# RWKV chunk products regrouped by scan direction, with per-direction readiness waits on the tensor engine

A Trainium2 kernel in raw Bass, reviewed for correctness before it was run.

## The reference

~~~python
import math
import jax, jax.numpy as jnp
from jax import lax
import numpy as np
D_MODEL = 1024
BATCH = 1
SEQ = 128
DEPTH = 2
DEC_BATCH = 1
DEC_SEQ = 256
PAST_LEN = 128
GRID_W = 64
D_MIX = D_MODEL
ATT_WIDTH = D_MIX // 4
SSD_WIDTH = 3 * D_MIX // 8
RWKV_WIDTH = D_MIX - ATT_WIDTH - SSD_WIDTH
SSD_HEAD_DIM = 64
SSD_HEADS = SSD_WIDTH // SSD_HEAD_DIM
SSD_GROUPS = 2
SSD_STATE = 64
SSD_CONV = 5
SSD_CHUNK = 128
SSD_CONV_DIM = SSD_WIDTH + 2 * SSD_GROUPS * SSD_STATE
RWKV_HEAD_DIM = 64
RWKV_HEADS = RWKV_WIDTH // RWKV_HEAD_DIM
DECAY_LORA = 64
AAA_LORA = 64
GATE_LORA = 128
RWKV_GN_EPS = 64e-5
ATT_V_DIM = 64
ATT_HEADS = ATT_WIDTH // ATT_V_DIM
ATT_QK_DIM = ATT_V_DIM // 2
ATT_Q_BLOCK = 128
ROPE_BASE = 10000.0
N_GROUPS = 4
EXPERTS_PER_GROUP = 4
N_EXPERTS = N_GROUPS * EXPERTS_PER_GROUP
EXPERT_HIDDEN = D_MODEL // 4
NORM_EPS = 1e-6
IN_WIDTHS = (SSD_CONV_DIM, SSD_WIDTH, 2 * SSD_HEADS,
             RWKV_WIDTH, RWKV_WIDTH, RWKV_WIDTH, DECAY_LORA, AAA_LORA, GATE_LORA,
             ATT_HEADS * 2 * ATT_QK_DIM, ATT_HEADS * 2 * ATT_QK_DIM, ATT_HEADS * ATT_V_DIM)
N_IN = sum(IN_WIDTHS)
IN_SPLITS = tuple(sum(IN_WIDTHS[:i + 1]) for i in range(len(IN_WIDTHS) - 1))
kernel_name = 'hybrid_ssd_rwkv7_diffattn_hmoe_prefix_dit_step'
F32 = jnp.float32
def rmsnorm(x, g, eps=NORM_EPS):
    xf = x.astype(F32)
    y = xf * lax.rsqrt(jnp.mean(xf * xf, axis=-1, keepdims=True) + eps)
    return (y * g.astype(F32)).astype(x.dtype)
def dwconv_centred(x, w, b):
    K = w.shape[0]
    y = lax.conv_general_dilated(x, w[:, None, :].astype(x.dtype), window_strides=(1,),
                                 padding=[(K // 2, K // 2)],
                                 dimension_numbers=('NWC', 'WIO', 'NWC'),
                                 feature_group_count=x.shape[-1])
    return y + b
def segsum(a):
    T = a.shape[-1]
    ae = jnp.broadcast_to(a[..., :, None], a.shape + (T,))
    ae = jnp.where(jnp.tril(jnp.ones((T, T), bool), -1), ae, 0.0)
    ss = jnp.cumsum(ae, axis=-2)
    return jnp.where(jnp.tril(jnp.ones((T, T), bool), 0), ss, -jnp.inf)
def ssd_scan(X, dA, Bh, Ch, init):
    b, s, h, p = X.shape
    n = Bh.shape[-1]
    q = SSD_CHUNK if s % SSD_CHUNK == 0 else s
    c = s // q
    dt = X.dtype
    Xc = X.reshape(b, c, q, h, p)
    Bc = Bh.reshape(b, c, q, h, n)
    Cc = Ch.reshape(b, c, q, h, n)
    A = jnp.transpose(dA.astype(F32).reshape(b, c, q, h), (0, 3, 1, 2))
    A_cs = jnp.cumsum(A, axis=-1)
    L = jnp.exp(segsum(A)).astype(dt)
    y_diag = jnp.einsum('bclhn,bcshn,bhcls,bcshp->bclhp', Cc, Bc, L, Xc)
    decay_states = jnp.exp(A_cs[..., -1:] - A_cs).astype(dt)
    states = jnp.einsum('bclhn,bhcl,bclhp->bchpn', Bc, decay_states, Xc)
    states = jnp.concatenate([init.astype(dt)[:, None], states], axis=1)
    chunk_tot = jnp.pad(A_cs[..., -1], ((0, 0), (0, 0), (1, 0)))
    decay_chunk = jnp.exp(segsum(chunk_tot)).astype(dt)
    new_states = jnp.einsum('bhzc,bchpn->bzhpn', decay_chunk, states)
    states, final = new_states[:, :-1], new_states[:, -1]
    y_off = jnp.einsum('bclhn,bchpn,bhcl->bclhp', Cc, states, jnp.exp(A_cs).astype(dt))
    return (y_diag + y_off).reshape(b, s, h, p), final
def ssd_branch(xbc, z, dt_raw, lp, init):
    xbc = jax.nn.silu(dwconv_centred(xbc, lp['ssd_conv_w'], lp['ssd_conv_b']))
    xs, bm, cm = jnp.split(xbc, [SSD_WIDTH, SSD_WIDTH + SSD_GROUPS * SSD_STATE], axis=-1)
    b, s, _ = xs.shape
    rep = SSD_HEADS // SSD_GROUPS
    xh = xs.reshape(b, s, SSD_HEADS, SSD_HEAD_DIM)
    bh = jnp.repeat(bm.reshape(b, s, SSD_GROUPS, SSD_STATE), rep, axis=2)
    ch = jnp.repeat(cm.reshape(b, s, SSD_GROUPS, SSD_STATE), rep, axis=2)
    dt = jax.nn.softplus(dt_raw.reshape(b, s, 2, SSD_HEADS) + lp['ssd_dt_bias'])
    a = -jnp.exp(lp['ssd_a_log'])
    rev = lambda t: jnp.flip(t, axis=1)
    y_f, s_f = ssd_scan(xh * dt[:, :, 0, :, None], dt[:, :, 0] * a[0], bh, ch, init[:, 0])
    y_b, s_b = ssd_scan(rev(xh * dt[:, :, 1, :, None]), rev(dt[:, :, 1] * a[1]), rev(bh), rev(ch), init[:, 1])
    y = y_f + rev(y_b) + lp['ssd_d'][:, None] * xh
    y = y.reshape(b, s, SSD_WIDTH) * jax.nn.silu(z)
    return rmsnorm(y, lp['ssd_norm_g']), jnp.stack([s_f, s_b], axis=1)
def rwkv_scan(r, w, k, v, kk, kka, s0, reverse):
    dt = s0.dtype
    xs = tuple(jnp.moveaxis(t.astype(dt), 1, 0) for t in (r, w, k, v, kk, kka))
    def step(S, inp):
        r_t, w_t, k_t, v_t, kk_t, kka_t = inp
        sa = jnp.einsum('bhvk,bhk->bhv', S, kk_t)
        S = (S * w_t[:, :, None, :] - sa[..., None] * kka_t[:, :, None, :]
             + v_t[..., None] * k_t[:, :, None, :])
        return S, jnp.einsum('bhvk,bhk->bhv', S, r_t)
    s_final, ys = lax.scan(step, s0, xs, reverse=reverse)
    return jnp.moveaxis(ys, 0, 1), s_final
def rwkv_branch(r, k, v, xw, xa, xg, lp, init):
    b, s, _ = r.shape
    heads = lambda t: t.reshape(b, s, RWKV_HEADS, RWKV_HEAD_DIM)
    g = jax.nn.sigmoid(xg) @ lp['rwkv_g2']
    kk = heads(k * lp['rwkv_kk']).astype(F32)
    kk = (kk * lax.rsqrt(jnp.maximum(jnp.sum(kk * kk, axis=-1, keepdims=True), 1e-24))).astype(k.dtype)
    tw = jnp.tanh(xw)
    ys, finals = [], []
    for d in range(2):
        wl = lp['rwkv_w0'][d] + tw @ lp['rwkv_w2'][d]
        decay = jnp.exp(-jnp.exp(-jax.nn.softplus(-wl) - 0.5))
        a = jax.nn.sigmoid(lp['rwkv_a0'][d] + xa @ lp['rwkv_a2'][d])
        kd = k * (1.0 + (a - 1.0) * lp['rwkv_ka'])
        y, sf = rwkv_scan(heads(r), heads(decay), heads(kd), heads(v), kk, kk * heads(a),
                          init[:, d], reverse=(d == 1))
        ys.append(y)
        finals.append(sf)
    yf = (ys[0] + ys[1]).astype(F32)
    mu = jnp.mean(yf, axis=-1, keepdims=True)
    var = jnp.mean(jnp.square(yf - mu), axis=-1, keepdims=True)
    yn = ((yf - mu) * lax.rsqrt(var + RWKV_GN_EPS)).reshape(b, s, RWKV_WIDTH)
    yn = (yn * lp['rwkv_ln_g'].astype(F32) + lp['rwkv_ln_b'].astype(F32)).astype(r.dtype)
    bonus = jnp.sum(heads(r) * heads(k) * lp['rwkv_rk'], axis=-1, keepdims=True) * heads(v)
    y = (yn + bonus.reshape(b, s, RWKV_WIDTH)) * g
    return y, jnp.stack(finals, axis=1)
def rope_1d(x, pos):
    half = x.shape[-1] // 2
    inv = ROPE_BASE ** (-jnp.arange(half, dtype=F32) / half)
    ang = pos[:, None] * inv[None, :]
    cos = jnp.cos(ang)[None, :, None, None, :].astype(x.dtype)
    sin = jnp.sin(ang)[None, :, None, None, :].astype(x.dtype)
    x1, x2 = x[..., :half], x[..., half:]
    return jnp.concatenate([x1 * cos - x2 * sin, x1 * sin + x2 * cos], axis=-1)
def rope_2d(x, row, col):
    half = x.shape[-1] // 2
    return jnp.concatenate([rope_1d(x[..., :half], row), rope_1d(x[..., half:], col)], axis=-1)
def grid_positions(n_tokens):
    rows = n_tokens // GRID_W
    row = jnp.repeat(jnp.arange(rows, dtype=F32), GRID_W)
    col = jnp.tile(jnp.arange(GRID_W, dtype=F32), rows)
    return row, col
def diff_attend(q, k, v, lam):
    b, s, h, m, d = q.shape
    blk = ATT_Q_BLOCK if s % ATT_Q_BLOCK == 0 else s
    nb = s // blk
    scale = d ** -0.5
    qb = jnp.moveaxis(q.reshape(b, nb, blk, h, m, d), 1, 0)
    def one(qblk):
        sc = jnp.einsum('bqhmd,bkhmd->bhmqk', qblk, k).astype(F32) * scale
        pr = jax.nn.softmax(sc, axis=-1)
        wgt = (pr[:, :, 0] - lam * pr[:, :, 1]).astype(v.dtype)
        return jnp.einsum('bhqk,bkhd->bqhd', wgt, v)
    o = lax.map(one, qb)
    return jnp.moveaxis(o, 0, 1).reshape(b, s, h, v.shape[-1])
def diff_attn_branch(q, k, v, lp, layer, pos, ctx_k, ctx_v):
    b, s, _ = q.shape
    q = rmsnorm(q.reshape(b, s, ATT_HEADS, 2, ATT_QK_DIM), lp['att_qnorm_g'])
    k = rmsnorm(k.reshape(b, s, ATT_HEADS, 2, ATT_QK_DIM), lp['att_knorm_g'])
    v = v.reshape(b, s, ATT_HEADS, ATT_V_DIM)
    if pos is not None:
        q = rope_2d(q, pos[0], pos[1])
        k = rope_2d(k, pos[0], pos[1])
    if ctx_k is None:
        k_all, v_all = k, v
    else:
        k_all = jnp.concatenate([ctx_k.astype(k.dtype), k], axis=1)
        v_all = jnp.concatenate([ctx_v.astype(v.dtype), v], axis=1)
    lam_init = 0.8 - 0.6 * math.exp(-0.3 * layer)
    lv = lp['att_lambda'].astype(F32)
    lam = jnp.exp(jnp.sum(lv[0] * lv[1])) - jnp.exp(jnp.sum(lv[2] * lv[3])) + lam_init
    o = diff_attend(q, k_all, v_all, lam)
    o = rmsnorm(o, lp['att_onorm_g']) * (1.0 - lam_init)
    return o.reshape(b, s, ATT_WIDTH), k, v
def hier_moe(x, lp):
    b, s, d = x.shape
    t = x.reshape(b * s, d)
    gp = jax.nn.softmax((t @ lp['moe_wg'] + lp['moe_bg']).astype(F32), axis=-1)
    g_val, g_idx = lax.top_k(gp, 1)
    el = (t @ lp['moe_we'] + lp['moe_be']).astype(F32).reshape(-1, N_GROUPS, EXPERTS_PER_GROUP)
    el = jnp.take_along_axis(el, g_idx[:, :, None], axis=1)[:, 0]
    e_val, e_idx = lax.top_k(jax.nn.softmax(el, axis=-1), 2)
    e_val = e_val / jnp.sum(e_val, axis=-1, keepdims=True)
    eid = g_idx * EXPERTS_PER_GROUP + e_idx
    gate = jnp.sum(jax.nn.one_hot(eid, N_EXPERTS, dtype=F32) * (g_val * e_val)[..., None], axis=1).astype(x.dtype)
    hid = jax.nn.silu(jnp.einsum('td,edf->tef', t, lp['moe_w1'])) * jnp.einsum('td,edf->tef', t, lp['moe_w3'])
    y = jnp.einsum('tef,efd->td', hid * gate[:, :, None], lp['moe_w2'])
    return y.reshape(b, s, d)
def trunk_layer(x, cond, lp, layer, pos, ssd_init, rwkv_init, ctx_k, ctx_v):
    mod = (jax.nn.silu(cond) @ lp['ada_w'] + lp['ada_b']).reshape(-1, 1, 6 * D_MODEL)
    sh1, sc1, g1, sh2, sc2, g2 = jnp.split(mod, 6, axis=-1)
    h = rmsnorm(x, lp['norm1_g']) * (1.0 + sc1) + sh1
    (xbc, z, dt_raw, r, k, v, xw, xa, xg, qa, ka, va) = jnp.split(h @ lp['w_in'], IN_SPLITS, axis=-1)
    y_ssd, st_ssd = ssd_branch(xbc, z, dt_raw, lp, ssd_init)
    y_rwkv, st_rwkv = rwkv_branch(r, k, v, xw, xa, xg, lp, rwkv_init)
    y_att, k_att, v_att = diff_attn_branch(qa, ka, va, lp, layer, pos, ctx_k, ctx_v)
    x = x + g1 * (jnp.concatenate([y_ssd, y_rwkv, y_att], axis=-1) @ lp['w_out'])
    h = rmsnorm(x, lp['norm2_g']) * (1.0 + sc2) + sh2
    x = x + g2 * hier_moe(h, lp)
    return x, k_att, v_att, st_ssd, st_rwkv
def setup_inputs(seed: int = 0) -> dict:
    key = jax.random.key(seed)
    keys = iter(jax.random.split(key, 64))
    L = DEPTH
    def nrm(shape, scale):
        return jax.random.normal(next(keys), shape, F32) * scale
    dt0 = jnp.exp(jax.random.uniform(next(keys), (L, 2, SSD_HEADS), F32)
                  * (math.log(0.1) - math.log(0.001)) + math.log(0.001))
    return {
        'x_prompt': nrm((BATCH, SEQ, D_MODEL), 1.0),
        'x_sample': nrm((DEC_BATCH, DEC_SEQ, D_MODEL), 1.0),
        'c': nrm((DEC_BATCH, D_MODEL), 1.0),
        'cache_attn_k': nrm((DEC_BATCH, L, PAST_LEN, ATT_HEADS, 2, ATT_QK_DIM), 1.0),
        'cache_attn_v': nrm((DEC_BATCH, L, PAST_LEN, ATT_HEADS, ATT_V_DIM), 1.0),
        'state_ssd': nrm((DEC_BATCH, L, 2, SSD_HEADS, SSD_HEAD_DIM, SSD_STATE), 0.3),
        'state_rwkv': nrm((DEC_BATCH, L, 2, RWKV_HEADS, RWKV_HEAD_DIM, RWKV_HEAD_DIM), 0.3),
        'c_ctx': nrm((D_MODEL,), 1.0),
        'ada_w': nrm((L, D_MODEL, 6 * D_MODEL), 0.5 * D_MODEL ** -0.5),
        'ada_b': nrm((L, 6 * D_MODEL), 0.02),
        'norm1_g': 1.0 + nrm((L, D_MODEL), 0.02),
        'norm2_g': 1.0 + nrm((L, D_MODEL), 0.02),
        'w_in': nrm((L, D_MODEL, N_IN), D_MODEL ** -0.5),
        'ssd_conv_w': nrm((L, SSD_CONV, SSD_CONV_DIM), SSD_CONV ** -0.5),
        'ssd_conv_b': nrm((L, SSD_CONV_DIM), 0.02),
        'ssd_dt_bias': dt0 + jnp.log(-jnp.expm1(-dt0)),
        'ssd_a_log': jnp.log(jax.random.uniform(next(keys), (L, 2, SSD_HEADS), F32, 1.0, 16.0)),
        'ssd_d': 1.0 + nrm((L, SSD_HEADS), 0.1),
        'ssd_norm_g': 1.0 + nrm((L, SSD_WIDTH), 0.02),
        'rwkv_w0': nrm((L, 2, RWKV_WIDTH), 1.0),
        'rwkv_w2': nrm((L, 2, DECAY_LORA, RWKV_WIDTH), 0.1),
        'rwkv_a0': nrm((L, 2, RWKV_WIDTH), 0.5),
        'rwkv_a2': nrm((L, 2, AAA_LORA, RWKV_WIDTH), AAA_LORA ** -0.5),
        'rwkv_g2': nrm((L, GATE_LORA, RWKV_WIDTH), GATE_LORA ** -0.5),
        'rwkv_kk': 0.85 + nrm((L, RWKV_WIDTH), 0.05),
        'rwkv_ka': 1.0 + nrm((L, RWKV_WIDTH), 0.05),
        'rwkv_rk': nrm((L, RWKV_HEADS, RWKV_HEAD_DIM), 0.1),
        'rwkv_ln_g': 1.0 + nrm((L, RWKV_WIDTH), 0.02),
        'rwkv_ln_b': nrm((L, RWKV_WIDTH), 0.02),
        'att_qnorm_g': 1.0 + nrm((L, ATT_QK_DIM), 0.02),
        'att_knorm_g': 1.0 + nrm((L, ATT_QK_DIM), 0.02),
        'att_lambda': nrm((L, 4, ATT_QK_DIM), 0.1),
        'att_onorm_g': 1.0 + nrm((L, ATT_V_DIM), 0.02),
        'w_out': nrm((L, D_MIX, D_MODEL), D_MIX ** -0.5),
        'moe_wg': nrm((L, D_MODEL, N_GROUPS), D_MODEL ** -0.5),
        'moe_bg': nrm((L, N_GROUPS), 0.01),
        'moe_we': nrm((L, D_MODEL, N_EXPERTS), D_MODEL ** -0.5),
        'moe_be': nrm((L, N_EXPERTS), 0.01),
        'moe_w1': nrm((L, N_EXPERTS, D_MODEL, EXPERT_HIDDEN), D_MODEL ** -0.5),
        'moe_w3': nrm((L, N_EXPERTS, D_MODEL, EXPERT_HIDDEN), D_MODEL ** -0.5),
        'moe_w2': nrm((L, N_EXPERTS, EXPERT_HIDDEN, D_MODEL), EXPERT_HIDDEN ** -0.5),
    }
def reference(x_prompt, x_sample, c, cache_attn_k, cache_attn_v, state_ssd, state_rwkv, c_ctx,
              ada_w, ada_b, norm1_g, norm2_g, w_in, ssd_conv_w, ssd_conv_b, ssd_dt_bias, ssd_a_log,
              ssd_d, ssd_norm_g, rwkv_w0, rwkv_w2, rwkv_a0, rwkv_a2, rwkv_g2, rwkv_kk, rwkv_ka, rwkv_rk,
              rwkv_ln_g, rwkv_ln_b, att_qnorm_g, att_knorm_g, att_lambda, att_onorm_g, w_out,
              moe_wg, moe_bg, moe_we, moe_be, moe_w1, moe_w3, moe_w2):
    yp, ys = x_prompt, x_sample
    bp = x_prompt.shape[0]
    pos = grid_positions(x_sample.shape[1])
    new_k, new_v, new_ssd, new_rwkv = [], [], [], []
    for l in range(DEPTH):
        lp = {
            'ada_w': ada_w[l], 'ada_b': ada_b[l], 'norm1_g': norm1_g[l], 'norm2_g': norm2_g[l],
            'w_in': w_in[l], 'ssd_conv_w': ssd_conv_w[l], 'ssd_conv_b': ssd_conv_b[l],
            'ssd_dt_bias': ssd_dt_bias[l], 'ssd_a_log': ssd_a_log[l], 'ssd_d': ssd_d[l],
            'ssd_norm_g': ssd_norm_g[l], 'rwkv_w0': rwkv_w0[l], 'rwkv_w2': rwkv_w2[l],
            'rwkv_a0': rwkv_a0[l], 'rwkv_a2': rwkv_a2[l], 'rwkv_g2': rwkv_g2[l], 'rwkv_kk': rwkv_kk[l],
            'rwkv_ka': rwkv_ka[l], 'rwkv_rk': rwkv_rk[l], 'rwkv_ln_g': rwkv_ln_g[l], 'rwkv_ln_b': rwkv_ln_b[l],
            'att_qnorm_g': att_qnorm_g[l], 'att_knorm_g': att_knorm_g[l], 'att_lambda': att_lambda[l],
            'att_onorm_g': att_onorm_g[l], 'w_out': w_out[l], 'moe_wg': moe_wg[l], 'moe_bg': moe_bg[l],
            'moe_we': moe_we[l], 'moe_be': moe_be[l], 'moe_w1': moe_w1[l], 'moe_w3': moe_w3[l],
            'moe_w2': moe_w2[l],
        }
        zero_ssd = jnp.zeros((bp, 2, SSD_HEADS, SSD_HEAD_DIM, SSD_STATE), x_prompt.dtype)
        zero_rwkv = jnp.zeros((bp, 2, RWKV_HEADS, RWKV_HEAD_DIM, RWKV_HEAD_DIM), x_prompt.dtype)
        yp, k_l, v_l, s_l, r_l = trunk_layer(yp, c_ctx, lp, l, None, zero_ssd, zero_rwkv, None, None)
        new_k.append(k_l)
        new_v.append(v_l)
        new_ssd.append(s_l)
        new_rwkv.append(r_l)
        ys, _, _, _, _ = trunk_layer(ys, c, lp, l, pos, state_ssd[:, l], state_rwkv[:, l],
                                     cache_attn_k[:, l], cache_attn_v[:, l])
    return (yp, ys, jnp.stack(new_k, axis=1), jnp.stack(new_v, axis=1),
            jnp.stack(new_ssd, axis=1), jnp.stack(new_rwkv, axis=1))
_drawn_inputs = setup_inputs
def setup_inputs(seed=0):
    import zlib
    import numpy as np
    out = dict(_drawn_inputs(seed))
    spreads = {}
    factors = {'state_rwkv': 8.0,
     'norm2_g': 3.767,
     'ssd_d': 2.915,
     'ssd_norm_g': 6.606,
     'rwkv_kk': 5.114,
     'rwkv_ln_g': 8.0,
     'rwkv_ln_b': 7.581,
     'att_qnorm_g': 8.0,
     'att_lambda': 3.937,
     'att_onorm_g': 8.0,
     'moe_bg': 5.263,
     'moe_be': 6.675}
    for name, (base, spread) in spreads.items():
        noise = np.random.default_rng([zlib.crc32(name.encode()), seed]).standard_normal(out[name].shape)
        drawn = base * np.exp(spread * noise) if base else spread * noise
        out[name] = __import__('jax').numpy.asarray(drawn.astype(out[name].dtype))
    for name, factor in factors.items():
        out[name] = (out[name] * factor).astype(out[name].dtype)
    return out
~~~

## The kernel before

This version passed the check below.

Parts that the change does not touch are left out, as marked.

~~~python
import math
from contextlib import ExitStack
import numpy as np
import concourse.bass as bass
from concourse import mybir
F32 = mybir.dt.float32
BF16 = mybir.dt.bfloat16
F32R = mybir.dt.float32r
ACT = mybir.ActivationFunctionType
ALU = mybir.AluOpType
AXX = mybir.AxisListType.X
P = 128
D = 1024
KD = D // P
DEPTH = 2
CTX, LAT = 128, 256
NT = CTX + LAT
TT = NT // P
HEADS = 6
NJ = 3
N_IN = 3212
COL = dict(xbc=0, z=640, dt=1024, r=1036, k=1420, v=1804, xw=2188, xa=2252, xg=2316, qa=2444, ka=2700, va=2956)
EXPERTS, HIDDEN = 16, 256
SLOT = KD * 256
RING = 6
G = math.exp(-0.5)
NEG = -1.0e30
PAD = [2, 134, 262]
CONVW = 388
TOF = [0, 132, 260]
TILE_OF = ((0, 1, 2), (0, 2, 1))
IN_SLOTS = [[("xs0", 0), ("xs1", 128)], [("xs2", 256), ("B", 384)], [("C", 512), ("z0", 640)],
# ... lines 33 to 36 left out
N_INS = len(IN_SLOTS)
ADA_FIRST, ADA_LATER = 8, 16
IN_SLOT0 = ADA_FIRST
ADA_SLOT0 = IN_SLOT0 + N_INS
LORA_SLOT = ADA_SLOT0 + ADA_LATER
ADA_GROUPS, ADA_EARLY = (ADA_FIRST + ADA_LATER) // 2, ADA_FIRST // 2
OUT_SLOT = LORA_SLOT + 1
PRE_SLOTS = OUT_SLOT + 4
LAYER_SLOTS = PRE_SLOTS + 3 * EXPERTS
assert PRE_SLOTS % RING == 0 and LAYER_SLOTS % RING == 0 and RING == 6
C_ID, C_ONE, C_B32, C_B64, C_UI, C_LI, C_US, C_LS, C_ROT, C_NF, C_NB = (128 * i for i in range(11))
C_LV = 128 * 11
C_LVT = C_LV + 7 * 128
C_COS = C_LVT + 7 * 128
C_SIN = C_COS + LAT
C_SCAN = C_SIN + LAT
C_IOTA = C_SCAN + NT
C_EPS, C_GN, C_KKB = C_IOTA + 4, C_IOTA + 5, C_IOTA + 6
C_N = C_IOTA + 8
ROWS_A = [("conv_w", 25), ("conv_b", 5), ("ssd_g", 3), ("w0", 6), ("a0", 6), ("kk", 3), ("ka", 3), ("rk", 3),
          ("ln_g", 3), ("ln_b", 3), ("qn", 1), ("kn", 1), ("on", 1)]
ROWS_B = [("ada_b", 48), ("n1", 8), ("n2", 8)]
NA = sum(n for _, n in ROWS_A)
NB = sum(n for _, n in ROWS_B)
PAR = {}
# ... lines 62 to 65 left out
BC = dict(dt_bias=0, a_log=12, d=24, rbias=30, lam=50, lami=178)
NBC = 180
SH1, SC1, G1, SH2, SC2, G2 = (8 * i for i in range(6))
def shape_constants():
    c = np.zeros((P, C_N), np.float32)
    i, j = np.arange(P)[:, None], np.arange(P)[None, :]
    put = lambda at, m: c.__setitem__((slice(None), slice(at, at + m.shape[1])), m.astype(np.float32))
    put(C_ID, i == j)
    put(C_ONE, np.ones((P, P)))
# ... lines 75 to 108 left out
def layer_constants():
    li = [0.8 - 0.6 * math.exp(-0.3 * l) for l in range(DEPTH)]
    return np.array([[x, 1.0 - x] for x in li], np.float32)
def job_order():
    def ada(q):
        return ([(f"at{q - 1}", "v")] if q > ADA_EARLY else []) + [(f"ar{q}", "a")]
    jobs = [(f"ar{q}", "a") for q in range(ADA_EARLY)]
    jobs += [("sum1", "a"), ("prmA", "v"), ("prmB", "v"), ("sst", "v"), ("rst", "v"), ("kct", "v"), ("ada", "v"), ("dt", "v")]
    for slot in IN_SLOTS:
        for name, _ in slot:
            jobs += [("va0", "a"), ("va1", "a")] if name == "va" else [(name, "a")]
    jobs += [("cs", "v")] + ada(4)
    jobs += [(f"xtr{t}", "a") for t in range(TT)] + ada(5)
    jobs += [(f"lst{t}", "v") for t in range(TT)]
    for t in range(TT):
        jobs += [(f"csr{t}{i}", "a") for i in range(3)]
        jobs += [(f"cb{t}0", "v"), (f"cb{t}1", "v")] + ada(6 + t) + [(f"ya{t}", "v"), (f"yb{t}", "v")]
    jobs += [("sfin0", "a"), ("sfin1", "a")] + ada(9) + [("sn", "a")]
    jobs += [(f"qn{c}", "a") for c in range(4)]
    jobs += [("kout", "a"), ("rot0", "v"), ("rot1", "v")]
    for u in range(2 * TT + 1):
        if u < 2 * TT:
            jobs += [(f"sc{u // 2}{u % 2}{i}", "a") for i in range(4)]
        if u > 0:
            t, j = divmod(u - 1, 2)
            jobs += [(f"wt{t}{j}0", "a"), (f"wt{t}{j}1", "a"), (f"pv{t}{j}", "v")]
    jobs += [("on0", "a"), ("on1", "a")]
    jobs += [(f"kn{j}", "v") for j in range(NJ)]
    for d in range(2):
        for j in range(NJ):
            jobs += [(f"lw{d}{j}", "a"), (f"la{d}{j}", "a")]
        jobs += ada(10 + d)
    jobs += [(f"vt{t}", "a") for t in range(TT)] + [(f"at{ADA_GROUPS - 1}", "v")]
    for s in range(3):
        for d in range(2):
            jobs += [(f"bt{s}{d}", "a"), (f"kt{s}{d}", "a")]
        for g in range(4):
            jobs += [(f"L1{s}{g}", "v"), (f"LT{s}{g}", "v")] + [(f"{n}{s}{g}", "a") for n in ("L2", "M1", "M2")]
        for lv in range(1, 7):
            jobs += [(f"W{s}{lv}{g}", "v") for g in range(4)]
            for g in range(4):
                jobs += ([(f"X{s}{lv}{g}", "a")] if lv < 6 else []) + [(f"T{s}{lv}{g}", "a")]
        jobs += [(f"rh{s}{g}", "v") for g in range(4)]
        jobs += [(f"u{s}{g}", "v") for g in range(4)]
        jobs += [(f"ry{s}{d}", "v") for d in range(2)]
        jobs += [(f"rs{s}{d}", "v") for d in range(2)]
        if s == 0:
            jobs += [("rfin0", "a"), ("rfin1", "a")]
    jobs += [(f"mu{j}", "v") for j in range(NJ)]
    jobs += [(f"var{j}", "a") for j in range(NJ)]
    jobs += [(f"bon{j}", "v") for j in range(NJ)]
    jobs += [(f"gt{j}", "v") for j in range(NJ)]
    jobs += [(f"out{m}", "v") for m in range(KD)]
    jobs += [("sum2", "a"), ("rtr", "v"), ("rt", "v")]
    jobs += [(f"gb{e}", "a") for e in range(EXPERTS)]
    jobs += [(f"ytr{c}", "v") for c in range(KD)]
    return jobs
class Job:
    def __init__(self, n, by, count, before):
        self.n, self.by, self.count, self.before = n, by, count, before
def job_table(order):
    table, counts, listed = {}, {"v": 0, "a": 0}, []
    for n, (name, by) in enumerate(order):
        counts[by] += 1
        table[name] = Job(n, by, counts[by], listed[n - 8] if n >= 8 else None)
        listed.append(table[name])
    assert len(table) == len(order)
    return table, counts
PRE = [(f"x{c}", "v") for c in range(KD)] + [("cond", "a")]
POST = [(f"o{t}{h}", "a") for t in range(TT) for h in range(2)]
def build(nc, A, O, consts_d, lconst_d):
    with ExitStack() as ctx:
        def sb(name, n, dt=F32):
            return ctx.enter_context(nc.sbuf_tensor(name, [P, n], dt))
        twice = [("ring", RING * SLOT), ("h_t", KD * NT), ("y_t", KD * NT), ("rkv", 9 * NT), ("ar_b", 9216), ("ar_a", 7680)]
        with ExitStack() as first:
            ring, h_t, y_t, rkv_f, ar_b, ar_a = [first.enter_context(nc.sbuf_tensor(name, [P, n], F32)) for name, n in twice]
        ring_r, h_r, y_r, rkv_r, ar_br, ar_ar = [ctx.enter_context(nc.sbuf_tensor(name + "_r", [P, n], F32R)) for name, n in twice]
# ... lines 187 to 208 left out
        ps = ctx.enter_context(nc.psum_tensor("ps", [P, 8, 512], F32))
# ... lines 210 to 239 left out
        unit = lambda a, k: a[:, 1536 * k:1536 * (k + 1)].rearrange("p (g i t) -> p g i t", g=4, i=3)
        m_lt, m_l2, m_m1, m_m2, m_nw = (unit(ar_a, k) for k in range(5))
        m_x, m_xt = unit(h_t, 0), unit(h_t, 1)
        rhs_b = h_t[:, 0:768].rearrange("p (g i v) -> p g i v", g=4, i=3)
# ... lines 244 to 255 left out
        vat = ar_b[:, 8124:8892].rearrange("p (t n) -> p t n", t=TT)
        f_al, f_rho, f_be, f_ka = ([three(ar_b, 4 * d + k) for d in range(2)] for k in range(4))
        hid_hi = ar_br[:, 0:768].rearrange("p (m t) -> p m t", m=2)
        hid_lo = ar_br[:, 768:1536].rearrange("p (m t) -> p m t", m=2)
# ... lines 260 to 297 left out
        names = ("bank_full emptied_v emptied_a v_chain a_chain par_in bc_in init_in wsmall_in stats_sq mod_ready "
                 "h_part h_ready x_ready conv_raw conv_in conv_done dt_pre dt_sp dt_one cs_pre cs_exp xw_ready s_ready "
                 "csr_read ec_ready d_ready e_ready cd_ready g_ready ssd_y yssd_sq stage_ssd stage_rwkv stage_kv "
                 "lam_pre lam_exp qk_sq qk_rs qk_ready sc_max sc_exp w_ready o_ready att_done kk_sq kk_max kk_rs "
                 "lora_ready decay_pre decay_exp f_ready nw_ready x1_ready s0_ready rwkv_y bon_in gn_c gn_rs y_ready "
                 "x2_ready h2_part h2_ready rt_pre rt_exp gate_ready moe_y moe_tok out_free xin_in rwkv_st zx s_moe "
                 "t_moe t2_moe hp_moe hi_moe lo_moe hhi_moe hlo_moe hc_ready hc2_ready kx_ready rho_ready hhi_in hlo_in hi_in lo_in mask_in mask_done hid_moe tok_done sn_rs on_rs passed").split()
        S = {n: ctx.enter_context(nc.semaphore(n)) for n in names}
        cleared = [S[n] for n in names if n not in ("par_in", "bc_in", "init_in", "wsmall_in", "xin_in")]
        ring_full = [ctx.enter_context(nc.semaphore(f"ring_full{i}")) for i in range(RING)]
        ring_free = ctx.enter_context(nc.semaphore("ring_free"))
        engine_done = ctx.enter_context(nc.semaphore("engine_done"))
        sp_passed = ctx.enter_context(nc.semaphore("sp_passed"))
        go_on = ctx.enter_context(nc.semaphore("go_on"))
        gone_on = ctx.enter_context(nc.semaphore("gone_on"))
        cst_in = ctx.enter_context(nc.semaphore("cst_in"))
        cst_rest = ctx.enter_context(nc.semaphore("cst_rest"))
        stored = ctx.enter_context(nc.semaphore("stored"))
# ... lines 316 to 405 left out
        EXTRA = 32
# ... lines 407 to 414 left out
        def _(g):
# ... lines 416 to 421 left out
            def mask_step(s):
                for g4 in range(4):
                    up = g4 < 2
                    for n, (dst, mk) in enumerate(((m_l2, C_US if up else C_LS), (m_m1, C_UI if up else C_LI), (m_m2, C_UI if up else C_LI))):
                        g.wait_ge(S["mask_in"], 12 * s + 3 * g4 + n + 1)
                        g.tensor_tensor(dst[:, g4], dst[:, g4], cc(mk).unsqueeze(1).to_broadcast([P, 3, P]), ALU.mult).then_inc(S["mask_done"], 1)
            g.memset(zer[:, :], 0.0).then_inc(S["zx"], 1)
            g.wait_ge(S["zx"], 1)
            clear(0)
            with g.Fori(0, DEPTH) as l:
# ... lines 432 to 441 left out
                for d in range(2):
                    g.wait_ge(S["decay_exp"], 4 * d + 4)
                    g.tensor_tensor(f_rho[d][:, :, :], rkv[:, 0:3, :], en[:, :, :], ALU.mult).then_inc(S["rho_ready"], 1)
                mask_step(0)
                g.wait_ge(S["stage_rwkv"], 2)
# ... lines 447 to 453 left out
            for t in range(TT):
                g.wait_ge(S["tok_done"], 2 * t + 2)
                dst = O[0][0] if t == 0 else O[1][0, 128 * (t - 1):128 * t]
                g.dma_start(dst, xin[:, t, :]).then_inc(stored, 16)
            g.wait_ge(stored, DEPTH * 128 + 48)
        @block.tensor
        def _(pe):
# ... lines 461 to 489 left out
            with pe.Fori(0, DEPTH) as l:
# ... lines 491 to 605 left out
                for t in range(TT):
# ... lines 607 to 612 left out
                    for gg in range(2):
                        b = claim(f"cb{t}{gg}")
                        r = slice(64 * gg, 64 * gg + 64)
                        full(mm(b[:, 0:P], conv[r, 3, TOF[t]:TOF[t] + P], conv[r, 4, TOF[t]:TOF[t] + P]))
                    ada(6 + t)
# ... lines 618 to 620 left out
                    for gg in range(2):
                        b = claim(f"y{'ab'[gg]}{t}")
                        r = slice(64 * gg, 64 * gg + 64)
                        for hh in range(3):
                            h = 3 * gg + hh
# ... lines 626 to 656 left out
                def scores(t, j):
                    for i4 in range(4):
                        b = claim(f"sc{t}{j}{i4}")
                        r = slice(32 * i4, 32 * i4 + 32)
                        q = qk[r, j, P * t:P * t + P]
                        if t == 0:
# ... lines 663 to 683 left out
                                v = cv[:, 64 * h:64 * h + 64] if kb == 0 else vat[:, kb, 64 * h:64 * h + 64]
                            i = mm(b[64 * hh:64 * hh + 64, 0:P], v, wt_at[:, hh, P * kb:P * kb + P], kb == 0, kb == nb - 1)
                    full(i)
                scores(0, 0)
                for u in range(2 * TT):
                    if u + 1 < 2 * TT:
                        scores((u + 1) // 2, (u + 1) % 2)
                    weighted_values(u // 2, u % 2)
                for j in range(2):
                    pe.wait_ge(S["o_ready"], j + 1)
                    b = claim(f"on{j}")
                    full(mm(b[:, 0:NT], cc(C_B64), sq_at[:, j, :]))
                pe.wait_ge(S["kk_sq"], 1)
                for j in range(NJ):
                    b = claim(f"kn{j}")
                    full(mm(b[:, 0:NT], cc(C_B64), en[:, j, :]))
                arrived(LORA_SLOT)
                for d in range(2):
                    for j in range(NJ):
                        lo = slot(LORA_SLOT)[:, 0:768].rearrange("p (d n) -> p d n", d=2)
                        b = claim(f"lw{d}{j}")
                        full(mm(b[:, 0:NT], lo[0:64, d, P * j:P * j + P], xwa[0:64, :]))
                        b = claim(f"la{d}{j}")
                        full(mm(b[:, 0:NT], lo[64:128, d, P * j:P * j + P], xwa[64:128, :]))
                    ada(10 + d)
                for t in range(TT):
                    b = claim(f"vt{t}")
                    for j in range(NJ):
                        i = tr(b[:, P * j:P * j + P], rkv[:, 6 + j, P * t:P * t + P])
                    full(i)
                ada(12)
                for s in range(3):
                    for d in range(2):
                        t = TILE_OF[d][s]
                        c = slice(P * t, P * t + P)
                        if s == 0:
                            pe.wait_ge(S["f_ready"], 2)
                            pe.wait_ge(S["rho_ready"], 2)
                        for w, f in ((0, f_be), (1, f_ka)):
                            b = claim(f"{'bk'[w]}t{s}{d}")
                            for j in range(NJ):
                                i = tr(b[:, P * j:P * j + P], f[d][:, j, c])
                            full(i)
                    for g4 in range(4):
                        d, par_ = g4 // 2, g4 % 2
                        t = TILE_OF[d][s]
                        c = slice(P * t, P * t + P)
                        r = slice(64 * par_, 64 * par_ + 64)
                        for name, lh, rh in (("L1", f_al, f_be), ("LT", f_be, f_al), ("L2", f_ka, f_al), ("M1", f_be, f_rho), ("M2", f_ka, f_rho)):
                            b = claim(f"{name}{s}{g4}")
                            for j in range(NJ):
                                i = mm(b[:, P * j:P * j + P], lh[d][r, j, c], rh[d][r, j, c])
                            full(i)
                    for lv in range(1, 7):
                        for g4 in range(4):
                            if lv == 1:
                                pe.wait_ge(S["x1_ready"], 2 * (4 * s + g4) + 2)
                            else:
                                pe.wait_ge(S["emptied_a"], table[f"T{s}{lv - 1}{g4}"].count)
                            b = claim(f"W{s}{lv}{g4}")
                            for j in range(NJ):
                                i = mm(b[:, P * j:P * j + P], m_lt[:, g4, j, :], m_x[:, g4, j, :])
                            full(i)
                        for g4 in range(4):
                            pe.wait_ge(S["nw_ready"], 24 * s + 4 * (lv - 1) + g4 + 1)
                            if lv < 6:
                                b = claim(f"X{s}{lv}{g4}")
                                for j in range(NJ):
                                    i = mm(b[:, P * j:P * j + P], m_xt[:, g4, j, :], m_nw[:, g4, j, :])
                                full(i)
                            b = claim(f"T{s}{lv}{g4}")
                            for j in range(NJ):
                                i = mm(b[:, P * j:P * j + P], m_nw[:, g4, j, :], m_xt[:, g4, j, :])
                            full(i)
                    pe.wait_ge(S["s0_ready"], 2 * s + 2)
                    if s == 0:
                        pe.wait_ge(S["emptied_a"], table["vt2"].count)
                    pe.wait_ge(S["mask_done"], 12 * s + 12)
                    for g4 in range(4):
                        d, par_ = g4 // 2, g4 % 2
                        t = TILE_OF[d][s]
                        c = slice(P * t, P * t + P)
                        r = slice(64 * par_, 64 * par_ + 64)
                        b = claim(f"rh{s}{g4}")
                        for j in range(NJ):
                            h = 2 * j + par_
                            mm(b[:, 64 * j:64 * j + 64], f_al[d][r, j, c], srk[r, d, j, :], True, False)
                            i = mm(b[:, 64 * j:64 * j + 64], m_l2[:, g4, j, :], vtok[:, t, 64 * h:64 * h + 64], False, True)
                        full(i)
                    pe.wait_ge(S["emptied_a"], table[f"T{s}63"].count)
                    for g4 in range(4):
                        pe.wait_ge(S["emptied_v"], table[f"rh{s}{g4}"].count)
                        b = claim(f"u{s}{g4}")
                        for j in range(NJ):
                            i = mm(b[:, 64 * j:64 * j + 64], m_xt[:, g4, j, :], rhs_b[:, g4, j, :])
                        full(i)
                    for d in range(2):
                        pe.wait_ge(S["emptied_v"], table[f"u{s}{2 * d + 1}"].count)
                        t = TILE_OF[d][s]
                        c = slice(P * t, P * t + P)
                        b = claim(f"ry{s}{d}")
                        for par_ in range(2):
                            r = slice(64 * par_, 64 * par_ + 64)
                            for j in range(NJ):
                                h = 2 * j + par_
                                o = b[r, P * j:P * j + P]
                                mm(o, srk[r, d, j, :], f_rho[d][r, j, c], True, False)
                                mm(o, vtok[:, t, 64 * h:64 * h + 64], m_m2[:, 2 * d + par_, j, :], False, False)
                                i = mm(o, nu_b[:, 2 * d + par_, j, :], m_m1[:, 2 * d + par_, j, :], False, True)
                        full(i)
                    for d in range(2):
                        t = TILE_OF[d][s]
                        pe.wait_ge(S["emptied_a"], table[f"kt{s}{d}"].count)
                        b = claim(f"rs{s}{d}")
                        for par_ in range(2):
                            for j in range(NJ):
                                h = 2 * j + par_
                                o = b[64 * par_:64 * par_ + 64, 64 * j:64 * j + 64]
                                mm(o, bktok[:, d, 1, 64 * h:64 * h + 64], vtok[:, t, 64 * h:64 * h + 64], True, False)
                                i = mm(o, bktok[:, d, 0, 64 * h:64 * h + 64], nu_b[:, 2 * d + par_, j, :], False, True)
                        full(i)
                    if s == 0:
# ... lines 806 to 865 left out
                with pe.Fori(0, EXPERTS // 2) as jj:
                    for e in range(2):
# ... lines 868 to 883 left out
                        for m in range(2):
                            pe.wait_ge(S["t2_moe"], jj * 4 + (2 * e + m + 1))
                            for t in range(TT):
                                for hf in range(2):
                                    lh = [x[:, m, P * t:P * t + P] for x in (hid_hi, hid_lo)]
                                    rh = [w_hi[2][m][:, 512 * hf:512 * hf + 512], w[2][:, 1024 * m + 512 * hf:1024 * m + 512 * hf + 512]]
                                    for x, y in ((0, 0), (0, 1), (1, 0)):
                                        i = pe.matmul(ps[:, 2 * t + hf, :], lh[x], rh[y], start=False, stop=False, skip_group_check=True)
                        i.then_inc(ring_free, 1)
                for q in range(6):
# ... lines 894 to 910 left out
        def _(v):
# ... lines 912 to 915 left out
            def filled(name):
                v.wait_ge(S["bank_full"], tb[0][name].n + 1)
                return bank(tb[0][name])
            def tell(name):
                cnt[name] = cnt.get(name, 0) + 1
                v.sem_inc(S[name], 1)
            TTT = v.tensor_tensor
            STT = v.scalar_tensor_tensor
            TS = v.tensor_scalar
# ... lines 925 to 932 left out
            with v.Fori(0, DEPTH) as l:
# ... lines 934 to 983 left out
                do(TTT(dts[:, :, :], b[:, 0:36].rearrange("p (t u) -> p t u", t=3), dtb, ALU.add), "emptied_v")
                tell("dt_pre")
                v.wait_ge(S["dt_sp"], 3)
                do(STT(out=dts[:, :, :], in0=dts[:, :, :], scalar=0.0, in1=dta[:, :, :], op0=ALU.max, op1=ALU.add))
# ... lines 988 to 1270 left out
                v.wait_ge(S["emptied_a"], table[f"gb{EXPERTS - 1}"].count)
                tell("t_moe")
                with v.Fori(0, EXPERTS // 2) as jj:
                    for e in range(2):
                        for i3 in range(3):
                            k = PRE_SLOTS + 3 * e + i3
                            v.wait_ge(S["hi_moe"], jj * 12 + (6 * e + 2 * i3 + 2))
                            for hf in range(2):
                                part = slice(1024 * hf, 1024 * hf + 1024)
                                i = TTT(w_lo(k)[:, part], slot(k)[:, part], w_hi[i3][hf], ALU.subtract)
                            i.then_inc(S["lo_moe"], 1)
# ... lines 1282 to 1306 left out
        def _(a):
# ... lines 1308 to 1311 left out
            def filled(name):
                a.wait_ge(S["bank_full"], tb[0][name].n + 1)
                return bank(tb[0][name])
            def tell(name):
                cnt[name] = cnt.get(name, 0) + 1
                a.sem_inc(S[name], 1)
# ... lines 1318 to 1328 left out
            with a.Fori(0, DEPTH) as l:
                exp_ln_tables()
                def ada_copy(q):
                    b = filled(f"ar{q}")
                    if q > ADA_EARLY:
                        a.wait_ge(S["bank_full"], table[f"at{q - 1}"].n + 1)
                    do(act(ada_row(q), b[0:2, :], ACT.Copy), "emptied_a")
                for q in range(ADA_EARLY):
                    ada_copy(q)
# ... lines 1338 to 1347 left out
                a.wait_ge(S["hc_ready"], KD)
                do(act(hin_hi, hv, ACT.Copy), "hhi_in")
                def split_hi(n):
                    k = IN_SLOT0 + n
# ... lines 1352 to 1357 left out
                    for hf in range(2):
                        do(act(whi[hf], w[hf], ACT.Copy), "hi_in")
                split_hi(0)
                split_hi(1)
# ... lines 1362 to 1366 left out
                for n, slot_ in enumerate(IN_SLOTS):
                    for name, _ in slot_:
                        if name == "va":
                            b = filled("va0")
                            do(act(vat[:, 0:2, :], b[:, :].rearrange("p (t n) -> p t n", t=2), ACT.Copy), "emptied_a")
                            b = filled("va1")
                            do(act(vat[:, 2, :], b[:, 0:256], ACT.Copy), "emptied_a")
                            continue
                        b = filled(name)
                        if name in ("xs0", "xs1", "xs2", "B", "C"):
                            c = ("xs0", "xs1", "xs2", "B", "C").index(name)
                            do(act(xbcp[:, c, 2:130], b[:, 0:P], ACT.Copy))
                            do(act(xbcp[:, c, 134:390], b[:, P:NT], ACT.Copy), "emptied_a")
                        elif name[0] == "z":
                            do(act(zz[:, int(name[1]), :], b[:, 0:NT], ACT.Silu), "emptied_a")
                        elif name == "xwa":
                            do(act(xwa[0:64, :], b[0:64, 0:NT], ACT.Tanh))
                            do(act(xwa[64:128, :], b[64:128, 0:NT], ACT.Copy), "emptied_a")
                        elif name == "xg":
                            do(act(xg[:, :], b[:, 0:NT], ACT.Sigmoid), "emptied_a")
                        else:
                            if name[0] == "q":
                                dst = qk[:, int(name[1]), :]
                            elif name[0] == "k":
                                dst = qk[:, 2 + int(name[1]), :]
                            else:
                                dst = rkv[:, {"r": 0, "v": 6}[name[0]] + int(name[1]) if name[:2] != "rk" else 3 + int(name[2]), :]
                            do(act(dst, b[:, 0:NT], ACT.Copy), "emptied_a")
                    if n + 2 < N_INS:
                        split_hi(n + 2)
# ... lines 1397 to 1404 left out
                for t in range(TT):
                    b = filled(f"xtr{t}")
                    do(act(tok[:, t, :], b[:, :], ACT.Copy), "emptied_a")
                ada_copy(5)
                for t in range(TT):
                    if t > 0:
                        a.wait_ge(S["cd_ready"], 4 * t)
                    for q in range(3):
                        b = filled(f"csr{t}{q}")
                        a.wait_ge(S["csr_read"], 3 * t + q + 1)
                        do(act(ecs[:, 4 * q:4 * q + 4, :], b[:, :].rearrange("p (u t) -> p u t", u=4), ACT.Exp), "emptied_a")
                        tell("ec_ready")
                    for d in range(2):
                        a.wait_ge(S["d_ready"], 2 * t + d + 1)
# ... lines 1419 to 1421 left out
                for d in range(2):
                    b = filled(f"sfin{d}")
                    do(act(stg[0:64, 384 * d:384 * d + 384], b[0:64, 0:384], ACT.Copy), "emptied_a")
                    tell("stage_ssd")
                for j in range(NJ):
                    a.wait_ge(S["ssd_y"], j + 1)
# ... lines 1428 to 1437 left out
                b = filled("kout")
                do(act(stg[:, 768:1024], b[:, 0:256], ACT.Copy), "emptied_a")
                tell("stage_kv")
                for j in range(NJ):
                    do(act(kkn[:, j, :], rkv[:, 3 + j, :], ACT.Copy, scale=col("kk", j)))
                    do(act(kxa[:, j, :], rkv[:, 3 + j, :], ACT.Copy, scale=col("ka", j)), "kx_ready")
                sc = 32 ** -0.5
                def score_exp(u):
# ... lines 1446 to 1449 left out
                    for i4 in range(4):
                        b = filled(f"sc{t}{j}{i4}")
                        a.wait_ge(S["sc_max"], 4 * u + i4 + 1)
                        do(act(e_at2[u % 2][:, i4, 0:nk], b[:, 0:nk], ACT.Exp, scale=sc, bias=nmx2[u % 2][:, i4:i4 + 1],
                               accum_out=ssm2[u % 2][:, i4:i4 + 1]), "emptied_a")
                        tell("sc_exp")
                score_exp(0)
                for u in range(2 * TT):
# ... lines 1458 to 1461 left out
                    for hh in range(2):
                        b = filled(f"wt{t}{j}{hh}")
                        do(act(wt_at[:, hh, 0:nk], b[:, 0:nk], ACT.Copy), "emptied_a")
                for j in range(2):
                    b = filled(f"on{j}")
# ... lines 1467 to 1472 left out
                do(act(ep[:, :, :], ep[:, :, :], ACT.Exp, scale=-0.5, bias=cst[:, C_KKB:C_KKB + 1]), "kk_rs")
                for d in range(2):
                    if d == 1:
                        a.wait_ge(S["f_ready"], 1)
                        a.wait_ge(S["rho_ready"], 1)
                    for j in range(NJ):
                        b = filled(f"lw{d}{j}")
                        do(act(sig[:, j, :], b[:, 0:NT], ACT.Sigmoid, bias=col("w0", 3 * d + j)), "emptied_a")
                        tell("lora_ready")
                        b = filled(f"la{d}{j}")
                        do(act(aa[:, j, :], b[:, 0:NT], ACT.Sigmoid, bias=col("a0", 3 * d + j)), "emptied_a")
                        tell("lora_ready")
                    ada_copy(10 + d)
                    exp_ln_tables()
                    a.wait_ge(S["decay_pre"], d + 1)
                    pr = pre[d].rearrange("p j t -> p (j t)")
                    if d == 0:
                        do(act(pr, mref[:, 0:9], ACT.Exp, scale=-G), "decay_exp")
                        do(act(en[:, :, :], dd[:, :, :], ACT.Exp, scale=-G), "decay_exp")
                        do(act(ep[:, :, :], dd[:, :, :], ACT.Exp, scale=G), "decay_exp")
                        do(act(dx[:, :, :], dx[:, :, :], ACT.Exp, scale=-G), "decay_exp")
                    else:
                        do(act(pr, dd[:, :, :].rearrange("p j (t c) -> p (j t) c", c=P)[:, :, 127], ACT.Exp, scale=-G), "decay_exp")
                        do(act(en[:, :, :], dx[:, :, :], ACT.Exp, scale=G), "decay_exp")
                        do(act(ep[:, :, :], dx[:, :, :], ACT.Exp, scale=-G), "decay_exp")
                        do(act(dx[:, :, :], dd[:, :, :], ACT.Exp, scale=G), "decay_exp")
                for t in range(TT):
                    b = filled(f"vt{t}")
                    do(act(vtok[:, t, :], b[:, 0:NT], ACT.Copy), "emptied_a")
                for s in range(3):
                    if s > 0:
                        a.wait_ge(S["bank_full"], table[f"rs{s - 1}1"].n + 1)
                    for d in range(2):
                        for w in range(2):
                            b = filled(f"{'bk'[w]}t{s}{d}")
                            do(act(bktok[:, d, w, :], b[:, 0:NT], ACT.Copy), "emptied_a")
                    for g4 in range(4):
                        for name, dst in (("L2", m_l2), ("M1", m_m1), ("M2", m_m2)):
                            b = filled(f"{name}{s}{g4}")
                            do(act(dst[:, g4], b[:, 0:384].rearrange("p (i t) -> p i t", i=3), ACT.Copy), "emptied_a")
                            tell("mask_in")
                    for lv in range(1, 7):
                        for g4 in range(4):
                            if lv < 6:
                                b = filled(f"X{s}{lv}{g4}")
                                do(act(m_x[:, g4], b[:, 0:384].rearrange("p (i t) -> p i t", i=3), ACT.Copy), "emptied_a")
                            b = filled(f"T{s}{lv}{g4}")
                            do(act(m_xt[:, g4], b[:, 0:384].rearrange("p (i t) -> p i t", i=3), ACT.Copy), "emptied_a")
                    if s == 0:
                        a.wait_ge(S["out_free"], 1)
                        for d in range(2):
                            b = filled(f"rfin{d}")
                            do(act(stg[0:64, 384 * d:384 * d + 384], b[0:64, 0:384], ACT.Copy), "emptied_a")
                            tell("stage_rwkv")
                for j in range(NJ):
                    b = filled(f"var{j}")
                    do(act(dx[:, j, :], b[:, 0:NT], ACT.Ln, scale=1.0 / 64, bias=cst[:, C_GN:C_GN + 1]), "emptied_a")
                    do(act(dx[:, j, :], dx[:, j, :], ACT.Exp, scale=-0.5), "gn_rs")
                a.wait_ge(S["mod_ready"], 2)
                b = filled("sum2")
                do(act(rs[:, :], b[:, 0:NT], ACT.Ln, scale=1.0 / D, bias=eps), "emptied_a")
                do(act(rs[:, :], rs[:, :], ACT.Exp, scale=-0.5), "h2_part")
                for c in range(KD):
                    a.wait_ge(S["x2_ready"], KD + c + 1)
                    do(act(hv[:, c, P:NT], hv[:, c, P:NT], ACT.Identity, scale=gs[:, 8 + c, 0:1], bias=mod[:, SH2 + c, 0:1]), "h2_ready")
                a.wait_ge(S["hc2_ready"], KD)
                do(act(h_hi, hv, ACT.Copy), "hhi_moe")
                a.wait_ge(S["rt_pre"], 2)
                do(act(rg2, rg2, ACT.Exp), "rt_exp")
                do(act(r3, r3, ACT.Exp), "rt_exp")
                for e in range(EXPERTS):
                    b = filled(f"gb{e}")
                    do(act(gates[:, e, :], b[:, 0:NT], ACT.Copy), "emptied_a")
                tell("s_moe")
                with a.Fori(0, EXPERTS // 2) as jj:
                    for e in range(2):
                        for i3 in range(3):
# ... lines 1550 to 1553 left out
                            for hf in range(2):
                                act(w_hi[i3][hf], slot(k)[:, 1024 * hf:1024 * hf + 1024], ACT.Copy).then_inc(S["hi_moe"], 1)
                        for m in range(2):
                            n = 2 * e + m
# ... lines 1558 to 1562 left out
            for t in range(TT):
                for hf in range(2):
                    b = filled(f"o{t}{hf}")
                    do(act(xin[:, t, 512 * hf:512 * hf + 512], b[:, :], ACT.Copy), "emptied_a")
                    tell("tok_done")
_OUTS = [(1, CTX, D), (1, LAT, D), (1, DEPTH, CTX, 4, 2, 32), (1, DEPTH, CTX, 4, 64), (1, DEPTH, 2, HEADS, 64, 64), (1, DEPTH, 2, HEADS, 64, 64)]
def kernel(**inputs):
# ... lines 1570 to 1575 left out
    for name, value in inputs.items():
        value = _np.ascontiguousarray(value)
        arrays["in_" + name] = value
        aps[name] = nc.dram_tensor("in_" + name, value.shape, _mybir.dt.float32, kind="ExternalInput").ap()
    arrays["shape_constants"] = shape_constants()
    arrays["layer_constants"] = layer_constants()
    consts = nc.dram_tensor("shape_constants", (P, C_N), _mybir.dt.float32, kind="ExternalInput").ap()
    lconst = nc.dram_tensor("layer_constants", (DEPTH, 2), _mybir.dt.float32, kind="ExternalInput").ap()
    outs = [nc.dram_tensor(f"out_{i}", s, _mybir.dt.float32, kind="ExternalOutput").ap() for i, s in enumerate(_OUTS)]
# ... lines 1585 to 1588 left out
~~~

## The change

The change lets the tensor engine start the forward direction's RWKV work while the backward direction's decay factors are still being formed. In each chunk step the transposes `bt`/`kt` of direction `d` are followed at once by that direction's ten products `L1`, `LT`, `L2`, `M1`, `M2`. The waits on `f_ready` and `rho_ready` at `s == 0` become `d + 1`. The job list and the scalar engine's evacuation loop are regrouped in the same order, so the eight-bank rotation stays consistent.

~~~diff
--- before.py
+++ after.py
@@ -141,10 +141,10 @@
     jobs += [(f"vt{t}", "a") for t in range(TT)] + [(f"at{ADA_GROUPS - 1}", "v")]
     for s in range(3):
         for d in range(2):
             jobs += [(f"bt{s}{d}", "a"), (f"kt{s}{d}", "a")]
-        for g in range(4):
-            jobs += [(f"L1{s}{g}", "v"), (f"LT{s}{g}", "v")] + [(f"{n}{s}{g}", "a") for n in ("L2", "M1", "M2")]
+            for g in (2 * d, 2 * d + 1):
+                jobs += [(f"L1{s}{g}", "v"), (f"LT{s}{g}", "v")] + [(f"{n}{s}{g}", "a") for n in ("L2", "M1", "M2")]
         for lv in range(1, 7):
             jobs += [(f"W{s}{lv}{g}", "v") for g in range(4)]
             for g in range(4):
                 jobs += ([(f"X{s}{lv}{g}", "a")] if lv < 6 else []) + [(f"T{s}{lv}{g}", "a")]
@@ -716,25 +716,23 @@
                     for d in range(2):
                         t = TILE_OF[d][s]
                         c = slice(P * t, P * t + P)
                         if s == 0:
-                            pe.wait_ge(S["f_ready"], 2)
-                            pe.wait_ge(S["rho_ready"], 2)
+                            pe.wait_ge(S["f_ready"], d + 1)
+                            pe.wait_ge(S["rho_ready"], d + 1)
                         for w, f in ((0, f_be), (1, f_ka)):
                             b = claim(f"{'bk'[w]}t{s}{d}")
                             for j in range(NJ):
                                 i = tr(b[:, P * j:P * j + P], f[d][:, j, c])
                             full(i)
-                    for g4 in range(4):
-                        d, par_ = g4 // 2, g4 % 2
-                        t = TILE_OF[d][s]
-                        c = slice(P * t, P * t + P)
-                        r = slice(64 * par_, 64 * par_ + 64)
-                        for name, lh, rh in (("L1", f_al, f_be), ("LT", f_be, f_al), ("L2", f_ka, f_al), ("M1", f_be, f_rho), ("M2", f_ka, f_rho)):
-                            b = claim(f"{name}{s}{g4}")
-                            for j in range(NJ):
-                                i = mm(b[:, P * j:P * j + P], lh[d][r, j, c], rh[d][r, j, c])
-                            full(i)
+                        for g4 in (2 * d, 2 * d + 1):
+                            par_ = g4 % 2
+                            r = slice(64 * par_, 64 * par_ + 64)
+                            for name, lh, rh in (("L1", f_al, f_be), ("LT", f_be, f_al), ("L2", f_ka, f_al), ("M1", f_be, f_rho), ("M2", f_ka, f_rho)):
+                                b = claim(f"{name}{s}{g4}")
+                                for j in range(NJ):
+                                    i = mm(b[:, P * j:P * j + P], lh[d][r, j, c], rh[d][r, j, c])
+                                full(i)
                     for lv in range(1, 7):
                         for g4 in range(4):
                             if lv == 1:
                                 pe.wait_ge(S["x1_ready"], 2 * (4 * s + g4) + 2)
@@ -1505,13 +1503,13 @@
                     for d in range(2):
                         for w in range(2):
                             b = filled(f"{'bk'[w]}t{s}{d}")
                             do(act(bktok[:, d, w, :], b[:, 0:NT], ACT.Copy), "emptied_a")
-                    for g4 in range(4):
-                        for name, dst in (("L2", m_l2), ("M1", m_m1), ("M2", m_m2)):
-                            b = filled(f"{name}{s}{g4}")
-                            do(act(dst[:, g4], b[:, 0:384].rearrange("p (i t) -> p i t", i=3), ACT.Copy), "emptied_a")
-                            tell("mask_in")
+                        for g4 in (2 * d, 2 * d + 1):
+                            for name, dst in (("L2", m_l2), ("M1", m_m1), ("M2", m_m2)):
+                                b = filled(f"{name}{s}{g4}")
+                                do(act(dst[:, g4], b[:, 0:384].rearrange("p (i t) -> p i t", i=3), ACT.Copy), "emptied_a")
+                                tell("mask_in")
                     for lv in range(1, 7):
                         for g4 in range(4):
                             if lv < 6:
                                 b = filled(f"X{s}{lv}{g4}")
~~~

## The check

The check is the build for the chip, then a run in the instruction-level simulator with its race detector on. The run must end, and the outputs must be finite and agree with the reference within bounds. The ways it can end:

A. it passes
B. a data race: two accesses to the same memory (SBUF, PSUM or DRAM) that nothing orders, a PSUM bank conflict among them
C. a semaphore race: a wait that different increments can meet, or an increment or clear that is not ordered with a wait and can change what the wait sees
D. deadlock or hang: instructions wait on each other for ever, whether the build finds the cycle, the simulator stops, or the run times out
E. NaN or inf turns up in an output or on the way
F. wrong values: finite, but they differ from the reference by more than the check allows
G. a read of memory that was never written or still holds another tile's data, or an access out of bounds
H. the build refuses the kernel: no space, an operand or instruction that the hardware rules do not allow, or a check of the builder such as low-precision accumulation
I. the chip stops the program with an error

## The review, before the run

**Job order against the engines.** Per `(s, d)` the list is now bt, kt, then L1, LT, L2, M1, M2 for `g = 2d` and `2d+1`. The tensor engine claims in that order. The scalar engine empties bt, kt, then L2, M1, M2 twice, which is the "a" subsequence. The "v" subsequence (L1, LT for g = 0..3) is the same as before, so the unchanged vector loop still fits. The counts behind `table[...].count` are regenerated from this list. Safe.

**Bank rotation and deadlock.** Call bt00 number 0. Then L1/LT/L2/M1/M2 of g=0 are 2 to 6, those of g=1 are 7 to 11, and bt01 is 12. bt01 needs job 4 emptied, M1 of g=1 needs job 2, and LT of g=1 needs job 0. All these come earlier in their own engine's order. The scalar engine's exponentials for d=1 precede its vt and bt copies, so the vector engine can always finish the factors. No cycle was found.

**Semaphore counts.** `mask_in` still rises in g4-then-n order, 12 per step, matching `12 * s + 3 * g4 + n + 1`. `mask_done` 12s+12 is unchanged. `f_ready` and `rho_ready` each rise once per direction, and the scalar engine already uses 1 as "direction 0 finished".

**Operands of the early products.** `f_al, f_rho, f_be, f_ka` are `three(ar_b, 4 * d + k)`, eight disjoint blocks of 1152 columns. Reading d=0 while d=1 is written is safe.

**Destinations of the early products.** This place deserves the least trust. `m_lt, m_l2, m_m1, m_m2, m_nw` fill all of `ar_a` (5 × 1536 = 7680), and `m_x, m_xt` fill `h_t`. The decay temporaries `en, ep, dd, dx, sig, aa` need 6 × 1152 = 6912 columns.

Their placement is not shown, but there is little room elsewhere. The six paired tensors take 38784 words per partition, the constants 4104 and the residual about 3072. The Trainium skill's SBUF page gives about 208 KiB usable, or 53248 words. That leaves roughly 7300 for `stg`, the states, `vtok`, `bktok`, parameters and the rest. The factors use all of `ar_b`, so the temporaries very probably lie in `ar_a`.

The old `pe.wait_ge(S["f_ready"], 2)` and `pe.wait_ge(S["rho_ready"], 2)` therefore did two things. They ordered the operands, and through `bank_full` they held every write of the `m_*` tiles until the d=1 temporaries were dead. For s > 0 the scalar engine waits for `rs{s-1}1`. At s = 0 no other guard is visible.

After the change, the scalar engine finishes the d=1 exponentials, empties vt, bt and kt, and can then write `m_l2[:, 0]` (`ar_a` 1536:1920), `m_m1[:, 0]` (3072:3456) and `m_m2[:, 0]` (4608:4992). Meanwhile the vector engine may still read `ep`, `dx`, `aa` for the d=1 factors. GpSimd may still read `en` in `g.tensor_tensor(f_rho[d][:, :, :], rkv[:, 0:3, :], en[:, :, :], ALU.mult)`.

Bank rotation gives partial cover. L100 reuses the bank of `at10`, which the vector engine empties. If it does so only after its d=1 factors, its own reads are ordered. GpSimd's read of `en` is still not. Before the tensor engine reaches the `rho_ready` ≥ 2 wait, writes can cover 0:768, 1536:2304, 3072:3840 and 4608:5376. Those hit five of the six 1152-column blocks in `ar_a`. The change adds no wait on the scalar or vector side.

**gpsimd masks.** `mask_step(0)` follows both rho products in GpSimd's program order, but that does not order the scalar engine's raw copies.

**Numerics, shapes, dtypes.** The same matmuls run on the same slices. `t` and `c` come from the enclosing `d` loop and equal the old values. Safe.

The forecast would be a pass only if every live d=1 temporary avoids those ranges or a hidden wait covers them.

Chances: A 23%, B 67%, C 2%, D 3%, E 1%, F 2%, G 1%, H 1%, I 0%.

Forecast: B

## The result

The version failed with a data race.

~~~text
RaceCondition: Single-core race (core 0)
WRITE(ar_a) without proper synchronization with prior op READ(ar_a) which is DVE instruction #325, but this WRITE is only synchronized with DVE instructions through #319.
Prior Instruction I-5568 : DVE TensorTensor wait:S[v_chain]>=122 out=[dt.float32@ar_b_set+6912:[[9216, 128], [1, 1152]]] in=[dt.float32@ar_a_set+1152:[[7680, 128], [1, 1152]], dt.float32@ar_a_set+5760:[[7680, 128], [1, 1152]]] op=AluOpType.mult  update:S[v_chain]++1
Current Instruction I-7388 : ACT Activation wait:S[bank_full]>=158 out=[dt.float32@ar_a_set+1536:[[7680, 128], [1, 384]]] in=[dt.float32@ps_set+2560:[[4096, 128], [1, 384]], 0, 1, 0] func=ActivationFunctionType.Copy  update:S[emptied_a]++1
~~~

## The repair

A later version passed the same check. Against the failing version:

~~~diff
--- before.py
+++ after.py
@@ -1498,18 +1498,21 @@
                     b = filled(f"vt{t}")
                     do(act(vtok[:, t, :], b[:, 0:NT], ACT.Copy), "emptied_a")
                 for s in range(3):
                     if s > 0:
                         a.wait_ge(S["bank_full"], table[f"rs{s - 1}1"].n + 1)
                     for d in range(2):
                         for w in range(2):
                             b = filled(f"{'bk'[w]}t{s}{d}")
                             do(act(bktok[:, d, w, :], b[:, 0:NT], ACT.Copy), "emptied_a")
+                        if s == 0 and d == 0:
+                            a.wait_ge(S["f_ready"], 2)
+                            a.wait_ge(S["rho_ready"], 2)
                         for g4 in (2 * d, 2 * d + 1):
                             for name, dst in (("L2", m_l2), ("M1", m_m1), ("M2", m_m2)):
                                 b = filled(f"{name}{s}{g4}")
                                 do(act(dst[:, g4], b[:, 0:384].rearrange("p (i t) -> p i t", i=3), ACT.Copy), "emptied_a")
                                 tell("mask_in")
                     for lv in range(1, 7):
                         for g4 in range(4):
                             if lv < 6:
                                 b = filled(f"X{s}{lv}{g4}")
~~~

## Why

The changed wait, together with the regrouping, is the cause. Before the change the tensor engine ran `pe.wait_ge(S["f_ready"], 2)` and `pe.wait_ge(S["rho_ready"], 2)` before it claimed `bt00`. Every later `bank_full` value therefore implied that both directions' decay factors were finished. At `s == 0` the scalar engine had no wait of its own on the d=1 factors before these copies. It relied on `b = filled(...)`, that is, on `bank_full`, to know that its destination was free.

With `d + 1` in both waits, direction 0 needs only the first factors. All ten products of `g4` 0 and 1 are then issued before the tensor engine waits for 2 ahead of `bt01`. The `bank_full` values of the first of those products no longer imply that the d=1 factors are finished.

The message fits this column by column.

- **The read.** The DVE instruction writes `ar_b` from 6912, and 6912 = 6 × 1152. Block 6 is `4 * d + k` with d=1, k=2, so the output is `f_be[1]`. Its inputs are `ar_a` 1152:2304 and 5760:6912, two blocks that this d=1 product reads.
- **The write.** The scalar engine writes `ar_a` 1536:1920. `unit(ar_a, 1)` is `m_l2`, and its first 384 columns are `m_l2[:, 0]`. This is the L2 copy of `g4` 0. It lies inside 1152:2304.
- **The trip.** For s > 0 the scalar engine first waits for `rs{s-1}1`, so the write belongs to s = 0. Counting `job_order` with 25 jobs from `IN_SLOTS` puts `bt00` at 153 and `L200` at 157. That gives `bank_full>=158` and bank 157 mod 8 = 5, which matches PSUM offset 2560 = 5 × 512. The figure of 25 rests partly on lines left out.

The write is ordered after DVE instructions only up to #319, while the read is #325. The shown text does not say which instruction is #319. The bank reuse did not save it either. `L100` (155) takes over the bank of `at10` (147), which the vector engine empties. Since the ordering stops short of #325, that emptying must precede the `f_be[1]` product.

The repair puts two waits in the scalar engine at `s == 0 and d == 0`, after the `bt00`/`kt00` copies and before its first copy into an `m_*` tile. `a.wait_ge(S["f_ready"], 2)` orders the raw copies after the vector engine's d=1 factors, which removes the reported pair. `a.wait_ge(S["rho_ready"], 2)` does the same for GpSimd's product into `f_rho[1]`, which reads `en`.

This is a cure for the scalar engine's copies. There the waiting engine is the one that overwrites, and it waits for completion signals of the readers. The six copies of `g4` 0 and 1 are all behind it in program order. Those of `g4` 2 and 3 follow `bt01`, for which the tensor engine already waits for 2. The tensor engine keeps its early start, because its own waits stay at `d + 1`.

The regrouped claim order takes part in the fault, since it puts the products of `g4` 0 and 1 ahead of the tensor engine's wait for 2. It is not wrong in itself: the job list and claim order are unchanged in the version that passed.

Not settled: no run had only one of the two waits, so whether `rho_ready` is needed by itself was not run. It depends on where `en` lies, which is not shown. Which temporaries occupy blocks 1 and 5 is not shown either.

## On a chip

It can do harm on a chip: columns 1536:1920 are exactly the second 384-column plane (j = 1) of the block that `f_be[1]` reads, so an early scalar write would give wrong backward factors. The Trainium skill's page "Trainium Architecture — The Big Picture" says engines run in parallel and that unsynchronised access to the same memory is a real hazard. Whether the timing ever lets the write win is not shown.

## The review in hindsight

The forecast was right and so was the mechanism. The deciding step was the remark that the old waits "did two things": they ordered the operands, and through `bank_full` they held back writes into tiles that share `ar_a` with the d=1 temporaries.

The review also named the very columns of the report, "`m_l2[:, 0]` (`ar_a` 1536:1920)". It inferred from the space budget that the temporaries lie in `ar_a`, and the tool's input addresses show that two inputs of a d=1 factor do lie there.

One point was left open. The review left the vector engine's reads conditional, "If it does so only after its d=1 factors, its own reads are ordered", and called only GpSimd's read of `en` certainly unordered. The reported reader is the vector engine. The place where it empties `at10` is in lines left out, so the condition could not be closed by reading.

## What to carry to other kernels

When a wait is weakened because its operands need less, list what else it ordered downstream. A producer's wait can also be the only guard on where another engine puts the result. If the destination shares storage with temporaries that are still being read, check every engine that writes there, and put the stronger wait on each one that is not already ordered after the readers, as the repair did for the scalar engine. The producer's early start can then be kept, provided the new waits close no cycle. Check the overlap by column ranges of the shared arena, since tile names do not show it.
